# A change to a kernel

A Trainium2 kernel in Tile for eight cores. Each change is traced through the code before it is run; then its result is given, and at the end why.

## The inputs

From the reference program:

~~~python
D_MODEL = 2048
BATCH = 1
SEQ = 512
DEPTH = 1
GDN_HEADS = 8
GDN_DK = 128
GDN_DV = 128
GDN_CONV = 4
GDN_CHUNK = 64
GDN_QK = GDN_HEADS * GDN_DK
GDN_V = GDN_HEADS * GDN_DV
GDN_CONV_CH = 2 * GDN_QK + GDN_V
SWA_HEADS = 16
SWA_KV_HEADS = 4
SWA_HEAD_DIM = 64
SWA_WINDOW = 128
SWA_BLOCK = 128
SWA_Q = SWA_HEADS * SWA_HEAD_DIM
SWA_KV = SWA_KV_HEADS * SWA_HEAD_DIM
REL_BUCKETS = 32
REL_MAX_DIST = 128
EPS = 1e-6
IN_SPLITS = (GDN_QK, GDN_QK, GDN_V, GDN_V, GDN_HEADS, GDN_HEADS,
             SWA_Q, SWA_KV, SWA_KV, SWA_Q, D_MODEL, D_MODEL)
IN_COLS = sum(IN_SPLITS)
kernel_name = "hybrid_gdn_swa_gated_merge_block"
_first_inputs = setup_float32
_narrow_inputs = setup_float32
~~~

The reference program's inputs, by name, type and shape, before any split over the cores:

~~~text
x: bfloat16 [1, 512, 2048]
c: bfloat16 [1, 2048]
w_ada: bfloat16 [1, 2048, 6144]
b_ada: bfloat16 [1, 6144]
norm_gain: bfloat16 [1, 2048]
w_in: bfloat16 [1, 2048, 10768]
conv_w: bfloat16 [1, 4, 3072]
a_log: bfloat16 [1, 8]
dt_bias: bfloat16 [1, 8]
gdn_norm_gain: bfloat16 [1, 128]
q_norm_gain: bfloat16 [1, 64]
k_norm_gain: bfloat16 [1, 64]
sinks: bfloat16 [1, 16]
rel_bias: bfloat16 [32, 16]
w_branch_gdn: bfloat16 [1, 1024, 2048]
w_branch_swa: bfloat16 [1, 1024, 2048]
w_out: bfloat16 [1, 2048, 2048]
~~~

## The kernel

This version passes the check below.

~~~python
import math
import numpy as np
import ml_dtypes
import concourse.bass as bass
import concourse.tile as tile
from concourse import mybir
BF = mybir.dt.bfloat16
F32 = mybir.dt.float32
ACT = mybir.ActivationFunctionType
OP = mybir.AluOpType
AX = mybir.AxisListType
GROUPS = [list(range(8))]
NEG = -1e30
EPS = 1e-6
def input_shard_spec():
    return {}
def _bucket(d):
    if d < 16:
        return d
    return min(16 + int(math.log(d / 16.0) / math.log(8.0) * 16), 31)
def _consts():
    p = np.arange(128)
    parts, off, n = {}, {}, 0
    def add(name, a):
        nonlocal n
        parts[name] = a.astype(np.float32)
        off[name] = (n, n + a.shape[1])
        n += a.shape[1]
    add("id", np.eye(128))
    add("anti", np.eye(128)[::-1])
    add("tri", p[:, None] <= p[None, :])
    add("ones", np.ones((128, 128)))
    add("blk", (p[:, None] // 64 == p[None, :] // 64) / 64.0)
    add("mean", np.full((128, 128), 1 / 128.0))
    dup = np.zeros((128, 128))
    dup[np.arange(64), np.arange(64)] = 1
    dup[np.arange(64), 64 + np.arange(64)] = 1
    add("dup", dup)
    sc = np.zeros((128, 128))
    sc[0::32, :] = 1
    add("selq", sc)
    for k in range(7):
        s = 1 << k
        j, i = p[:, None], p[None, :]
        m = (j // (2 * s) == i // (2 * s)) & ((j & s) == 0) & ((i & s) != 0)
        add("lv%d" % k, m.astype(np.float32))
    oh = np.zeros((34, 384))
    for m in range(384):
        d = 255 - m
        if 0 <= d < 128:
            oh[_bucket(d), m] = 1
        else:
            oh[32:34, m] = NEG
    arr = np.concatenate([parts[k] for k in off], axis=1)
    return arr.astype(ml_dtypes.bfloat16), off, oh.astype(ml_dtypes.bfloat16)
def _sel():
    s = np.zeros((8, 128, 2), np.float32)
    for r in range(8):
        for j in range(4):
            s[r, 32 * j + r, 0] = 1
            s[r, 32 * j + 8 + r, 1] = 1
    return s
def kernel(tc, ins, outs):
    nc = tc.nc
    I = ins
    carr, coff, oarr = _consts()
    cdram = nc.inline_tensor(carr, name="constbf")
    sdram = nc.inline_tensor(_sel(), name="constsel")
    odram = nc.inline_tensor(oarr, name="constoh")
    pid = nc.partition_id()
    ds = bass.ds
    w_in = I["w_in"].rearrange("l (k p) c -> p (l k) c", p=128)
    wav = I["w_ada"].rearrange("l (k p) c -> p (l k) c", p=128)
    xv = I["x"].rearrange("b (t p) c -> p (b t) c", p=128)
    SYNC = mybir.DependencyInfo(mybir.DependencyClass.Sync, mybir.DependencyReason.DATA)
    LN2 = math.log(2.0)
    def after(a, b, why):
        tc.add_manual_dep(a.ins, b.ins.name, SYNC, reason=why)
    with (
        tc.sbuf_pool(name="sb", bufs=1) as sb,
        tc.sbuf_pool(name="wk", bufs=2) as wk,
        tc.psum_pool(name="pj", bufs=2) as pj,
        tc.psum_pool(name="gp", bufs=4) as gp,
        tc.psum_pool(name="sp", bufs=2) as sp,
        tc.tile_pool(name="dr", bufs=1, space=bass.MemoryType.DRAM) as dr,
        tc.manual_schedule(engines={mybir.EngineType.Activation, mybir.EngineType.SP, mybir.EngineType.PE, mybir.EngineType.DVE}),
    ):
        def S(name, shape, dt=BF, tag=None):
            return sb.tile(shape, dt, name=name, tag=tag or name)
        def W2(name, shape, dt=BF, tag=None, bufs=None):
            return wk.tile(shape, dt, name=name, tag=tag or name, bufs=bufs)
        clk = {"pe": 0.0, "act": 0.0, "dve": 0.0, "pool": 0.0}
        avail, freed, last, rings = {}, {}, {}, {}
        def nm_(ap):
            return ap.tensor.name
        def ready(x):
            if isinstance(x, (int, float)):
                return clk["pe"] + x
            return max(avail.get(nm_(x), 0.0), freed.get(nm_(x), 0.0))
        def run(eng, cost, outs_, ins_):
            t = max([clk[eng]] + [avail.get(nm_(a), 0.0) for a in ins_] + [freed.get(nm_(a), 0.0) for a in outs_])
            e = t + cost
            clk[eng] = e
            for a in outs_:
                avail[nm_(a)] = max(avail.get(nm_(a), 0.0), e + 0.15)
            for a in list(outs_) + list(ins_):
                last[nm_(a)] = max(last.get(nm_(a), 0.0), e + 0.15)
        def setav(ap, t):
            avail[nm_(ap)] = t
        def lane(n):
            x = 1
            for q in n.shape[1:]:
                x *= q
            return x
        def isap(x):
            return isinstance(x, bass.AP)
        class Eng:
            def __init__(self, e, key):
                self.e, self.key = e, key
            def preload_act_table_set(self, n):
                clk["act"] += 1.3
                return self.e.preload_act_table_set(n)
            def dma_start(self, **kw):
                return self.e.dma_start(**kw)
            def __getattr__(self, name):
                f = getattr(self.e, name)
                def call(*a, **kw):
                    o = [x for k, x in kw.items() if k in ("out", "accum_out") and isap(x)]
                    i = [x for k, x in kw.items() if k not in ("out", "accum_out") and isap(x)]
                    aps = [x for x in a if isap(x)]
                    if "out" not in kw:
                        o.append(aps[0])
                        aps = aps[1:]
                    i += aps
                    n = max(lane(x) for x in o + i) if name == "tensor_reduce" or "accum_out" in kw else lane(o[0])
                    if self.key == "act":
                        c = 0.1 + n * 0.00085 + (0.1 if "accum_out" in kw else 0)
                    elif self.key == "dve":
                        psum = any(nm_(x) in rings.get("psum", ()) for x in o + i)
                        f32 = any(x.dtype == F32 for x in o + i if lane(x) > 8)
                        c = 0.07 + n * (0.00105 if psum or f32 or name == "tensor_reduce" else 0.00055)
                    else:
                        c = 0.1 + n * 0.0021
                    run(self.key, c, o, i)
                    return f(*a, **kw)
                return call
        V, A, G, T = Eng(nc.vector, "dve"), Eng(nc.scalar, "act"), Eng(nc.gpsimd, "pool"), nc.tensor
        def ptile(pool, tag, bufs, name, shape, dt):
            t = pool.tile(list(shape), dt, name=name, tag=tag)
            ring = rings.setdefault(tag, [])
            if len(ring) >= bufs:
                freed[nm_(t[:])] = last.get(ring[-bufs], 0.0)
            ring.append(nm_(t[:]))
            rings.setdefault("psum", set()).add(nm_(t[:]))
            return t
        def PJ(name, shape=(128, 512), dt=F32):
            return ptile(pj, "pj", 2, name, shape, dt)
        def GP(name, shape=(128, 512), dt=F32):
            return ptile(gp, "gp", 4, name, shape, dt)
        def SP(name, shape=(128, 512), dt=F32):
            return ptile(sp, "sp", 2, name, shape, dt)
        def MM(out, lhsT, rhs, start=True, stop=True, **kw):
            run("pe", max(lane(rhs) * 0.000417 * (4 if rhs.dtype == F32 else 1), 0.065), [out], [lhsT, rhs])
            return T.matmul(out, lhsT=lhsT, rhs=rhs, start=start, stop=stop, **kw)
        def TR(out, in_, ident):
            run("pe", 0.07, [out], [in_])
            return T.transpose(out, in_, ident)
        cst = S("cst", [128, carr.shape[1]])
        def C(name):
            a, b = coff[name]
            return cst[:, a:b]
        rA = S("rA", [64, 128])
        rB = S("rB", [16, 128])
        scal = S("scal", [1, 4])
        wada = [S("wada%d" % i, [128, 8, 512], tag="B%d" % i) for i in range(2)]
        bgrow = S("bgrow", [1, 256])
        xp = S("xp", [64, 2048], tag="wbs")
        sel = S("sel", [128, 2], F32)
        relb = S("relb", [32, 2])
        oh = S("oh", [32, 384])
        mk = S("mk", [2, 384])
        epsc = S("epsc", [128, 1], F32)
        cactp = S("cactp", [128, 16, 32])
        wab = S("wab", [128, 16, 32])
        onef = S("onef", [128, 128], F32)
        D = nc.sync.dma_start
        A.preload_act_table_set("natural_log_exp_and_others")
        V.memset(epsc[:], EPS)
        V.memset(cactp[:], 0.0)
        V.memset(rB[:], 0.0)
        V.memset(wab[:], 0.0)
        V.memset(onef[:], 1.0)
        D(out=rA[0:16, :], in_=I["c"].rearrange("o (k p) -> (o k) p", p=128))
        A.dma_start(out=cst[:, 0:128], in_=cdram[:, 0:128])
        D(out=xp[:], in_=I["x"][0, ds(pid * 64, 64), :])
        A.dma_start(out=rA[16:32, :], in_=I["norm_gain"].rearrange("o (k p) -> (o k) p", p=128))
        A.dma_start(out=rA[32:64, :], in_=I["b_ada"][:, 0:4096].rearrange("o (k p) -> (o k) p", p=128))
        wpieces = (0, 4, 8, 12, 14, 16)
        for a, b in zip(wpieces, wpieces[1:]):
            D(out=wada[a // 8][:, a % 8:a % 8 + b - a, :], in_=wav[:, a:b, ds(pid * 512, 512)])
        A.dma_start(out=oh[:], in_=odram[0:32, :])
        A.dma_start(out=mk[:], in_=odram[32:34, :])
        A.dma_start(out=rB[12:13, :], in_=I["gdn_norm_gain"][:, :])
        A.dma_start(out=rB[13:14, 0:64], in_=I["q_norm_gain"][:, :])
        A.dma_start(out=rB[13:14, 64:128], in_=I["q_norm_gain"][:, :])
        A.dma_start(out=rB[14:15, 0:64], in_=I["k_norm_gain"][:, :])
        G.dma_start(out=relb[:], in_=I["rel_bias"][:, ds(pid * 2, 2)])
        for s in range(3):
            G.dma_start(out=rB[4 * s:4 * s + 4, :], in_=I["conv_w"][0, :, ds(pid * 128 + 1024 * s, 128)])
        G.dma_start(out=scal[:, 0:1], in_=I["a_log"][:, ds(pid, 1)])
        G.dma_start(out=scal[:, 1:2], in_=I["dt_bias"][:, ds(pid, 1)])
        G.dma_start(out=scal[:, 2:4], in_=I["sinks"][:, ds(pid * 2, 2)])
        idb = C("id")
        ps = SP("ps_rA", (128, 64), BF)
        TR(ps[:], rA[:], idb[0:64, 0:64])
        cA = S("cA", [128, 64], F32)
        V.tensor_copy(out=cA[:], in_=ps[:])
        ec = S("ec", [128, 16], F32)
        V.tensor_scalar(out=ec[:], in0=cA[:, 0:16], scalar1=-60.0, scalar2=None, op0=OP.max)
        A.activation(ec[:], ec[:], ACT.Exp, scale=-1.0)
        ssx = S("ssx", [64, 4], F32)
        jx = S("jx", [64, 2048], tag="wbg")
        A.activation(jx[:, 0:1088], xp[:, 0:1088], ACT.Square, accum_out=ssx[:, 0:1])
        V.tensor_scalar(out=ec[:], in0=ec[:], scalar1=1.0, scalar2=None, op0=OP.add)
        V.reciprocal(ec[:], ec[:])
        V.tensor_mul(out=cactp[:, :, 0], in0=cA[:, 0:16], in1=ec[:])
        V.scalar_tensor_tensor(out=jx[:, 1088:2048], in0=xp[:, 1088:2048], scalar=1.0, in1=xp[:, 1088:2048], op0=OP.mult, op1=OP.mult, accum_out=ssx[:, 1:2])
        V.tensor_add(out=ssx[:, 2:3], in0=ssx[:, 0:1], in1=ssx[:, 1:2])
        A.activation(ssx[:, 3:4], ssx[:, 2:3], ACT.Ln, scale=1.0 / 2048, bias=epsc[0:64, :])
        A.activation(ssx[:, 3:4], ssx[:, 3:4], ACT.Exp, scale=-0.5)
        V.tensor_scalar(out=xp[:, 0:1024], in0=xp[:, 0:1024], scalar1=ssx[:, 3:4], scalar2=None, op0=OP.mult)
        V.tensor_scalar(out=xp[:, 1024:2048], in0=xp[:, 1024:2048], scalar1=ssx[:, 3:4], scalar2=None, op0=OP.mult)
        pada = GP("ps_ada", (128, 128))
        def ada_mm(k0, k1):
            for k in range(k0, k1):
                for j in range(4):
                    MM(pada[32 * j:32 * j + 32, :], cactp[:, k, :], wada[k // 8][:, k % 8, 128 * j:128 * j + 128], start=k == 0, stop=k == 15, tile_position=(0, 32 * j))
        ada_mm(0, 4)
        xT = S("xT", [128, 16, 64])
        ps = [SP("ps_xT0", (128, 8, 64), BF), GP("ps_xT1", (128, 8, 64), BF)]
        for k in range(16):
            TR(ps[k // 8][:, k % 8, :], xp[:, k * 128:(k + 1) * 128], idb[0:64, 0:64])
        V.tensor_copy(out=xT[:, 0:8, :], in_=ps[0][:])
        A.copy(xT[:, 8:16, :], ps[1][:])
        ada_mm(4, 16)
        adar = S("adar", [128, 2, 128])
        V.tensor_copy(out=adar[:, 0, :], in_=pada[:])
        V.tensor_sub(out=adar[:, 1, :], in0=pada[:], in1=adar[:, 0, :])
        xg = [S("xg%d" % i, [128, 8, 256], tag="A%d" % i) for i in range(4)]
        adag = S("adag", [32, 256])
        with tc.collective(replica_groups=GROUPS, shared_outs=[t[:] for t in xg] + [adag[:]], sems=5, stream="x") as cc:
            def bx(i):
                return cc.remote_dma_broadcast_einops(xg[i][:], xT[:, 4 * i:4 * i + 4, :].rearrange("p k t -> p (k t)"), remote_sem=cc.sems[i], repeat="R p f -> S p R f")
            incs = [bx(0), bx(1)]
            inca = cc.remote_dma_broadcast_einops(adag[:], adar[0:128:32, :, :].rearrange("p h f -> p (h f)"), remote_sem=cc.sems[4], repeat="R p f -> S (R p) f")
            incs += [bx(2), bx(3)]
            trig = list(cc.triggers)
            cc.wait_inc(cc.sems[4], inca, acquire=[adag[:]])
            for i in range(4):
                cc.wait_inc(cc.sems[i], incs[i], acquire=[xg[i][:]])
        WT = {}
        def load_w(name, offs, pieces=1, gates=None):
            w = S("w_" + name, [128, 16, sum(n for _, n in offs)])
            kp = 16 // pieces
            for p_ in range(pieces):
                o = 0
                for off, n in offs:
                    d = D(out=w[:, p_ * kp:(p_ + 1) * kp, o:o + n], in_=w_in[:, p_ * kp:(p_ + 1) * kp, ds(off, n)])
                    if gates is not None:
                        after(d, gates[p_], "weights behind the first exchange")
                    o += n
            WT[name] = w
        NB = 128 * 8
        kvh = pid // 2
        load_w("kv", [(kvh * 64 + 5136, 64), (kvh * 64 + 5392, 64)], pieces=2, gates=[trig[1], trig[4]])
        load_w("qb", [(pid * 128 + 4112, 128)], pieces=2)
        D(out=cst[:, 128:NB], in_=cdram[:, 128:NB])
        load_w("k", [(pid * 128 + 1024, 128)])
        load_w("q", [(pid * 128, 128)])
        D(out=wab[:, :, 0:16], in_=w_in[:, :, 4096:4112])
        D(out=sel[:], in_=sdram[ds(pid, 1), :, :].rearrange("o p c -> p (o c)"))
        D(out=cst[:, NB:], in_=cdram[:, NB:])
        load_w("v", [(pid * 128 + 2048, 128)])
        load_w("zb", [(pid * 128 + 5648, 128)])
        load_w("za", [(pid * 128 + 3072, 128)])
        load_w("gb", [(pid * 256 + 8720, 256)])
        load_w("ga", [(pid * 256 + 6672, 256)])
        wbs = S("wbs", [128, 8, 256])
        D(out=wbs[:], in_=I["w_branch_swa"].rearrange("l (k p) c -> p (l k) c", p=128)[:, :, ds(pid * 256, 256)])
        wbg = S("wbg", [128, 8, 256])
        D(out=wbg[:], in_=I["w_branch_gdn"].rearrange("l (k p) c -> p (l k) c", p=128)[:, :, ds(pid * 256, 256)])
        wga = [S("wga%d" % i, [128, 8, 256], tag="w_" + "kq"[i]) for i in range(2)]
        for i in range(2):
            D(out=wga[i][:], in_=wav[:, 8 * i:8 * i + 8, ds(pid * 256 + 4096, 256)])
        D(out=bgrow[:], in_=I["b_ada"][:, ds(pid * 256 + 4096, 256)])
        wo = [S("wo%d" % i, [128, 8, 256], tag="w_" + ("kv", "qb")[i]) for i in range(2)]
        for i in range(2):
            D(out=wo[i][:], in_=I["w_out"].rearrange("l (k p) c -> p (l k) c", p=128)[:, 8 * i:8 * i + 8, ds(pid * 256, 256)])
        xo = S("xo", [128, 4, 256])
        D(out=xo[:], in_=xv[:, :, ds(pid * 256, 256)])
        pf = SP("pf", (2, 384))
        MM(pf[:], relb[:, :], oh[:])
        Fs = S("Fs", [2, 384])
        V.tensor_add(out=Fs[:], in0=pf[:], in1=mk[:])
        Fd = dr.tile([2, 384], BF, name="Fd")
        G.dma_start(out=Fd[:], in_=Fs[:])
        Br = S("Br", [128, 2, 256])
        fa = Fd[:]
        G.dma_start(out=Br[:], in_=bass.AP(fa.tensor, fa.offset, [[1, 128], [384, 2], [1, 256]]))
        ps = GP("ps_adac", (128, 32))
        MM(ps[:], adag[:, 0:128], idb[0:32, 0:32], start=True, stop=False)
        MM(ps[:], adag[:, 128:256], idb[0:32, 0:32], start=False, stop=True)
        adac = S("adac", [128, 32], F32)
        V.tensor_tensor(out=adac[:], in0=ps[:], in1=cA[:, 32:64], op=OP.add)
        ac = S("ac", [128, 16], F32)
        V.scalar_tensor_tensor(out=ac[:], in0=adac[:, 16:32], scalar=1.0, in1=cA[:, 16:32], op0=OP.add, op1=OP.mult)
        hTs = [S("hT%d" % i, [128, 8, 512], tag="C%d" % i) for i in range(2)]
        for k in range(16):
            src = xg[k // 4][:, :, (k % 4) * 64:(k % 4) * 64 + 64]
            dst = hTs[k // 8][:, k % 8, :].rearrange("p (r t) -> p r t", r=8)
            if k in (1, 4, 7, 10, 14):
                A.activation(dst, src, ACT.Identity, scale=ac[:, k:k + 1], bias=adac[:, k:k + 1])
            else:
                V.tensor_scalar(out=dst, in0=src, scalar1=ac[:, k:k + 1], scalar2=adac[:, k:k + 1], op0=OP.mult, op1=OP.add)
        ps = GP("ps_rB", (128, 16), BF)
        TR(ps[:], rB[:], idb[0:16, 0:16])
        cols = S("cols", [128, 16], F32)
        V.tensor_copy(out=cols[:], in_=ps[:])
        ps = SP("ps_scal", (128, 4))
        scalf = S("scalf", [1, 4], F32)
        V.tensor_copy(out=scalf[:], in_=scal[:])
        MM(ps[:], onef[0:1, :], scalf[:])
        scb = S("scb", [128, 4], F32)
        V.tensor_copy(out=scb[:], in_=ps[:])
        eal = S("eal", [128, 1], F32)
        A.activation(eal[:], scb[:, 0:1], ACT.Exp)
        gq = S("gq", [128, 1], F32)
        V.tensor_scalar(out=gq[:], in0=cols[:, 13:14], scalar1=0.125, scalar2=None, op0=OP.mult)
        gh = S("gh", [128, 1], F32)
        V.tensor_scalar(out=gh[:], in0=cols[:, 12:13], scalar1=0.5, scalar2=None, op0=OP.mult)
        idf = S("idf", [128, 128], F32)
        trif = S("trif", [128, 128], F32)
        selqf = S("selqf", [128, 128], F32)
        diag = S("diag", [128, 12, 128])
        for j in (4, 5, 6, 7, 0, 1, 2, 3):
            V.tensor_scalar(out=diag[:, j, :], in0=idb, scalar1=cols[:, j:j + 1], scalar2=None, op0=OP.mult)
        V.tensor_copy(out=idf[:], in_=idb)
        for j in (8, 9, 10, 11):
            G.tensor_scalar(out=diag[:, j, :], in0=idb, scalar1=cols[:, j:j + 1], scalar2=None, op0=OP.mult)
        G.tensor_copy(out=trif[:], in_=C("tri"))
        G.tensor_copy(out=selqf[:], in_=C("selq"))
        done = set()
        def proj(ps, name, c0=0, t0=0, t1=512):
            w = WT[name]
            setav(w[:], arrive.get(name, 0.0))
            yield [ps[:], w[:]]
            for k in range(16):
                MM(ps[:], w[:, k, c0:c0 + 128], hTs[k // 8][:, k % 8, t0:t1], start=k == 0, stop=k == 15)
                yield []
        R = {}
        th = [S("th%d" % i, [128, 2, 512], F32, tag="A%d" % i) for i in range(2)]
        zs = [S("zs%d" % i, [128, 512]) for i in range(2)]
        oo = [S("oo%d" % i, [128, 512]) for i in range(2)]
        def filler():
            for name in ("kv", "qb"):
                ps = PJ("pj_" + name)
                yield from proj(ps, name)
                R[name] = S("raw_" + name, [128, 512])
                A.copy(R[name][:], ps[:])
                done.add(name)
            for name in "kq":
                yield from rawproj(name)
            pab = PJ("pab")
            for kk in range(4):
                for j in range(4):
                    k = 4 * kk + j
                    MM(pab[32 * j:32 * j + 32, :], wab[:, k, :], hTs[k // 8][:, k % 8, :], start=kk == 0, stop=kk == 3, tile_position=(0, 32 * j))
            abp = S("abp", [128, 512], F32)
            A.copy(abp[:], pab[:])
            R["ab"] = abp
            done.add("abd")
            yield from rawproj("v")
            yield from zgate(1, "zb")
            done.add("zb")
            yield from zgate(0, "za")
            done.add("za")
            yield from ggate(1, "gb", 0, 512)
            yield from ggate(0, "ga", 0, 256)
            done.add("ga0")
            yield from gate_row()
            yield from wait("y0")
            yield from ggate(0, "ga", 256, 512)
            done.add("ga1")
        def rawproj(name):
            ps = PJ("pj_" + name)
            yield from proj(ps, name)
            raw = S("raw_" + name, [128, 515])
            V.memset(raw[:, 0:3], 0.0)
            (A.copy if name == "v" else V.tensor_copy)(raw[:, 3:515], ps[:])
            R[name] = raw
            done.add(name)
        def zgate(i, name):
            ps = PJ("pj_" + name)
            yield from proj(ps, name)
            e = W2("e_" + name, [128, 512], F32, "e_z", bufs=1)
            A.activation(e[:], ps[:], ACT.Tanh, scale=0.5)
            V.scalar_tensor_tensor(out=zs[i][:], in0=e[:], scalar=1.0, in1=ps[:], op0=OP.add, op1=OP.mult)
        def ggate(i, name, t0, t1):
            for m in range(2):
                ps = PJ("pj_" + name, (128, t1 - t0))
                yield from proj(ps, name, 128 * m, t0, t1)
                A.activation(th[i][:, m, t0:t1], ps[:], ACT.Tanh, scale=0.5)
        gbc = S("gbc", [128, 256], F32)
        def gate_row():
            ps = PJ("ps_gate", (128, 256))
            for kk in range(4):
                for j in range(4):
                    k = 4 * kk + j
                    MM(ps[32 * j:32 * j + 32, :], cactp[:, k, :], wga[k // 8][:, k % 8, :], start=kk == 0, stop=kk == 3, tile_position=(0, 32 * j))
                    yield []
            gr = S("gr", [128, 256], F32)
            V.tensor_scalar(out=gr[:], in0=ps[:], scalar1=0.5, scalar2=None, op0=OP.mult)
            bgf = S("bgf", [1, 256], F32)
            V.tensor_scalar(out=bgf[:], in0=bgrow[:], scalar1=0.5, scalar2=None, op0=OP.mult)
            ps = PJ("ps_gbc", (128, 256))
            yield [gr[:]]
            MM(ps[:], selqf[:], gr[:], start=True, stop=False)
            MM(ps[:], onef[0:1, :], bgf[:], start=False, stop=True)
            V.tensor_copy(out=gbc[:], in_=ps[:])
        mx = S("mx", [128, 2, 4], F32)
        sm_ = S("smx", [128, 2, 4], F32)
        es = S("es", [128, 2, 4], F32)
        nm = S("nm", [128, 2, 4], F32)
        pr = S("pr", [128, 2, 4, 256], tag="pr")
        PT = S("PT", [128, 2, 4, 256], tag="PT")
        og = [S("og%d" % i, [128, 8, 512], tag="B%d" % i) for i in range(2)]
        def wait(key):
            while key not in done:
                yield 0.2
        def swa():
            def qknorm(ps, rows_n, gcol, name):
                sq = S("sq_" + name, [rows_n, 512])
                A.activation(sq[:], ps[0:rows_n, :], ACT.Square)
                pm_ = SP("pms_" + name, (rows_n, 512))
                yield [sq[:], pm_[:]]
                MM(pm_[:], C("blk")[0:rows_n, 0:rows_n], sq[:])
                l = W2("l_" + name, [rows_n, 512], F32, "lnt")
                A.activation(l[:], pm_[:], ACT.Ln, bias=epsc[0:rows_n, :])
                A.activation(l[:], l[:], ACT.Exp, scale=-0.5)
                o = S("n_" + name, [rows_n, 512])
                V.scalar_tensor_tensor(out=o[:], in0=ps[0:rows_n, :], scalar=gcol, in1=l[:], op0=OP.mult, op1=OP.mult)
                R["n" + name] = o
            yield from wait("kv")
            kvb = R["kv"]
            yield from qknorm(R["kv"], 64, cols[0:64, 14:15], "k")
            yield [kvb[:]]
            pv = SP("pv", (128, 4, 128), BF)
            for n in range(4):
                TR(pv[:, n, :], kvb[:, n * 128:(n + 1) * 128], idb)
            vtok = S("vtok", [128, 4, 64])
            A.mul(vtok[:], pv[:, :, 64:128], 0.5)
            pd = SP("pdup")
            yield [R["nk"][:], pd[:]]
            MM(pd[:], C("dup")[0:64, :], R["nk"][:])
            kd2 = S("kd2", [128, 512])
            V.tensor_copy(out=kd2[:], in_=pd[:])
            yield from wait("qb")
            yield from qknorm(R["qb"], 128, gq[:], "q")
            qn = R["nq"]
            done.add("swanorm")
            yield from wait("texp")
            yield [qn[:], kd2[:]]
            def piece(b2, h):
                pl = SP("pl%d%d" % (b2, h), (128, 2, 256))
                yield [pl[:]]
                for i in range(2):
                    n = 2 * b2 + i
                    lo_ = 0 if n else 128
                    k0 = (n - 1) * 128 + lo_
                    MM(pl[:, i, lo_:256], C("anti"), Br[:, h, lo_:256], start=True, stop=False)
                    MM(pl[:, i, lo_:256], qn[64 * h:64 * h + 64, n * 128:(n + 1) * 128], kd2[64 * h:64 * h + 64, k0:(n + 1) * 128], start=False, stop=True)
                if b2 == 0:
                    V.tensor_reduce(out=mx[:, h, 0:1], in_=pl[:, 0, 128:256], axis=AX.X, op=OP.max)
                    V.tensor_reduce(out=mx[:, h, 1:2], in_=pl[:, 1, :], axis=AX.X, op=OP.max)
                else:
                    V.tensor_reduce(out=mx[:, h, 2:4], in_=pl[:], axis=AX.X, op=OP.max)
                c2 = slice(2 * b2, 2 * b2 + 2)
                V.tensor_scalar(out=nm[:, h, c2], in0=mx[:, h, c2], scalar1=scb[:, 2 + h:3 + h], scalar2=-1.0, op0=OP.max, op1=OP.mult)
                V.tensor_scalar(out=es[:, h, c2], in0=nm[:, h, c2], scalar1=scb[:, 2 + h:3 + h], scalar2=None, op0=OP.add)
                for i in range(2):
                    n = 2 * b2 + i
                    lo_ = 0 if n else 128
                    A.activation(pr[:, h, n, lo_:256], pl[:, i, lo_:256], ACT.Exp, bias=nm[:, h, n:n + 1], accum_out=sm_[:, h, n:n + 1])
                A.activation(es[:, h, c2], es[:, h, c2], ACT.Exp)
            def norm(b2):
                c2 = slice(2 * b2, 2 * b2 + 2)
                V.tensor_add(out=es[:, :, c2], in0=es[:, :, c2], in1=sm_[:, :, c2])
                V.reciprocal(es[:, :, c2], es[:, :, c2])
                for h in range(2):
                    for n in (2 * b2, 2 * b2 + 1):
                        lo_ = 0 if n else 128
                        V.tensor_scalar(out=pr[:, h, n, lo_:256], in0=pr[:, h, n, lo_:256], scalar1=es[:, h, n:n + 1], scalar2=None, op0=OP.mult)
            for b2 in range(2):
                yield from piece(b2, 0)
                yield from piece(b2, 1)
                norm(b2)
            yield [pr[:]]
            ob = S("ob", [128, 512])
            pob = SP("pob")
            for n in range(4):
                b0 = 0 if n else 1
                ptp = SP("ptp", (128, 2, 256), BF)
                yield [ptp[:]]
                for h in range(2):
                    for b in range(b0, 2):
                        TR(ptp[:, h, b * 128:(b + 1) * 128], pr[:, h, n, b * 128:(b + 1) * 128], idb)
                A.copy(PT[:, :, n, b0 * 128:256], ptp[:, :, b0 * 128:256])
                yield [PT[:]]
                for h in range(2):
                    for b in range(b0, 2):
                        MM(pob[64 * h:64 * h + 64, n * 128:(n + 1) * 128], vtok[:, n - 1 + b, :], PT[:, h, n, b * 128:(b + 1) * 128], start=b == b0, stop=b == 1, tile_position=(0, 64 * h))
            V.tensor_copy(out=ob[:], in_=pob[:])
            done.add("pv")
            yield from wait("zb")
            G.tensor_mul(out=oo[1][:], in0=ob[:], in1=zs[1][:])
            done.add("oo1")
        def conv_silu(name, s):
            raw = R[name]
            pc = GP("pc_" + name)
            for tap in range(4):
                MM(pc[:], diag[:, 4 * s + tap, :], raw[:, tap:tap + 512], start=tap == 0, stop=tap == 3)
            e = W2("e_" + name, [128, 512], F32, "e_silu")
            A.activation(e[:], pc[:], ACT.Tanh, scale=0.5)
            o = S("cv_" + name, [128, 512])
            V.scalar_tensor_tensor(out=o[:], in0=e[:], scalar=1.0, in1=pc[:], op0=OP.add, op1=OP.mult)
            R["c" + name] = o
        def gdn():
            yield from wait("k")
            yield from wait("swanorm")
            A.preload_act_table_set("exp_and_others")
            yield [R["k"][:]]
            conv_silu("k", 1)
            kT = R["ck"]
            sqk = S("sqk", [128, 2, 512])
            V.tensor_mul(out=sqk[:, 0, :], in0=kT[:], in1=kT[:])
            yield from wait("q")
            yield [R["q"][:]]
            conv_silu("q", 0)
            qT = R["cq"]
            V.tensor_mul(out=sqk[:, 1, :], in0=qT[:], in1=qT[:])
            A.preload_act_table_set("natural_log_exp_and_others")
            yield from wait("abd")
            done.add("gstart")
            abp = R["ab"]
            yield [abp[:]]
            ps = GP("ps_ab", (128, 4, 2))
            for n in range(4):
                MM(ps[:, n, :], abp[:, n * 128:(n + 1) * 128], sel[:])
            U8 = S("U8", [128, 8], F32)
            V.tensor_scalar(out=U8[:, 0:4], in0=ps[:, :, 1], scalar1=scb[:, 1:2], scalar2=None, op0=OP.add)
            V.tensor_scalar(out=U8[:, 4:8], in0=ps[:, :, 0], scalar1=-1.0, scalar2=None, op0=OP.mult)
            ab8 = S("ab8", [128, 8], F32)
            V.scalar_tensor_tensor(out=ab8[:], in0=U8[:], scalar=-1.0, in1=U8[:], op0=OP.mult, op1=OP.min)
            A.activation(ab8[:], ab8[:], ACT.Exp)
            A.activation(ab8[:], ab8[:], ACT.Ln, bias=1.0)
            sp8 = S("sp8", [128, 8], F32)
            V.scalar_tensor_tensor(out=sp8[:], in0=U8[:], scalar=0.0, in1=ab8[:], op0=OP.max, op1=OP.add)
            g4 = S("g4", [128, 4], F32)
            V.tensor_scalar(out=g4[:], in0=sp8[:, 0:4], scalar1=eal[:], scalar2=-1.0, op0=OP.mult, op1=OP.mult)
            yield [g4[:]]
            pg = GP("pg", (128, 8))
            MM(pg[:, 0:4], trif[:], g4[:])
            MM(pg[:, 4:8], onef[:], g4[:])
            gc = S("gc", [128, 8], F32)
            V.tensor_copy(out=gc[:], in_=pg[:])
            yield [sqk[:]]
            pn = GP("pn", (128, 8))
            for s in range(2):
                for n in range(4):
                    MM(pn[:, 4 * s + n:4 * s + n + 1], sqk[:, s, n * 128:(n + 1) * 128], C("ones")[:, 0:1])
            lnr = S("lnr", [128, 8], F32)
            A.activation(lnr[:], pn[:], ACT.Ln, scale=0.25, bias=epsc[:])
            V.tensor_scalar(out=lnr[:], in0=lnr[:], scalar1=-0.5, scalar2=-LN2, op0=OP.mult, op1=OP.add)
            ex = S("ex", [128, 24], F32)
            M, P, Q, KD, GL, LB = (ex[:, 4 * i:4 * i + 4] for i in range(6))
            V.tensor_sub(out=M, in0=lnr[:, 0:4], in1=gc[:, 0:4])
            V.tensor_add(out=P, in0=lnr[:, 0:4], in1=gc[:, 0:4])
            V.tensor_sub(out=P, in0=P, in1=sp8[:, 4:8])
            V.scalar_tensor_tensor(out=Q, in0=lnr[:, 4:8], scalar=-0.5 * math.log(128.0), in1=gc[:, 0:4], op0=OP.add, op1=OP.add)
            exx = S("exx", [128, 20], F32)
            eP, eKD, eGL, eB = exx[:, 0:4], exx[:, 8:12], exx[:, 12:16], exx[:, 16:20]
            AT = S("AT", [128, 4, 128])
            qd = S("qd", [128, 512])
            CT = [[None] * 7, [None] * 7]
            Um, Tm, LT = [None, None], [None, None], [None, None]
            def halfmask(name):
                return C(name).unsqueeze(1).to_broadcast([128, 2, 128])
            pks = []
            for x in range(2):
                pk_ = GP("pkk%d" % x, (128, 2, 128))
                for i in range(2):
                    c = slice((2 * x + i) * 128, (2 * x + i + 1) * 128)
                    MM(pk_[:, i, :], kT[:, c], kT[:, c])
                pks.append(pk_)
            yield [ex[:]]
            prs = [GP("prP%d" % x, (128, 2, 128)) for x in range(2)]
            for n in range(4):
                MM(prs[n // 2][:, n % 2, :], P[:, n:n + 1].to_broadcast([128, 128]), idf[:])
            for x in range(2):
                d = W2("dP%d" % x, [128, 2, 128], F32, "dP")
                e = W2("eL%d" % x, [128, 2, 128], F32, "eL")
                for i in range(2):
                    n = 2 * x + i
                    V.tensor_scalar(out=d[:, i, :], in0=prs[x][:, i, :], scalar1=M[:, n:n + 1], scalar2=20.0, op0=OP.add, op1=OP.min)
                A.activation(e[:], d[:], ACT.Exp)
                L = S("LT%d" % x, [128, 2, 128])
                V.tensor_mul(out=L[:], in0=pks[x][:], in1=e[:])
                for k in range(7):
                    CT[x][k] = S("CT%d%d" % (k, x), [128, 2, 128])
                V.tensor_mul(out=CT[x][0][:], in0=L[:], in1=halfmask("lv0"))
                u = W2("U%d_0" % x, [128, 2, 128], BF, "U%d" % x)
                V.tensor_sub(out=u[:], in0=halfmask("id"), in1=CT[x][0][:])
                Um[x] = u
                LT[x] = L
            for x in range(2):
                V.tensor_mul(out=CT[x][1][:], in0=LT[x][:], in1=halfmask("lv1"))
            for k in range(2, 7):
                for x in range(2):
                    (V if k == 2 else G).tensor_mul(out=CT[x][k][:], in0=LT[x][:], in1=halfmask("lv%d" % k))
            V.tensor_add(out=KD, in0=M, in1=gc[:, 4:8])
            V.tensor_copy(out=GL, in_=gc[:, 4:8])
            V.tensor_scalar(out=LB, in0=sp8[:, 4:8], scalar1=-1.0, scalar2=-LN2, op0=OP.mult, op1=OP.add)
            A.activation(exx[:], ex[:, 4:24], ACT.Exp)
            A.preload_act_table_set("exp_and_others")
            done.add("texp")
            yield [Um[0][:]]
            for x in range(2):
                pt = GP("pT%d" % x, (128, 2, 128), BF)
                for i in range(2):
                    TR(pt[:, i, :], Um[x][:, i, :], idb)
                t = W2("T%d_0" % x, [128, 2, 128], BF, "T%d" % x)
                A.copy(t[:], pt[:])
                Tm[x] = t
            yield [Tm[0][:], CT[0][1][:]]
            def level(k):
                W = [None, None]
                for x in range(2):
                    pw = GP("pw%d%d" % (k, x), (128, 2, 128))
                    for i in range(2):
                        MM(pw[:, i, :], CT[x][k][:, i, :], Tm[x][:, i, :])
                    w = W2("W%d%d" % (k, x), [128, 2, 128], BF, "W%d" % x)
                    A.copy(w[:], pw[:])
                    W[x] = w
                yield [W[0][:], Um[0][:]]
                pus = [None, None]
                for x in range(2):
                    pu = pus[x] = GP("pu%d%d" % (k, x), (128, 2, 2, 128))
                    for i in range(2):
                        if k < 6:
                            MM(pu[:, 1, i, :], Um[x][:, i, :], W[x][:, i, :])
                    for i in range(2):
                        MM(pu[:, 0, i, :], W[x][:, i, :], Um[x][:, i, :])
                if k < 6:
                    for x in range(2):
                        t = W2("T%d_%d" % (x, k), [128, 2, 128], BF, "T%d" % x)
                        V.tensor_sub(out=t[:], in0=Tm[x][:], in1=pus[x][:, 1])
                        Tm[x] = t
                for x in range(2):
                    u = W2("U%d_%d" % (x, k), [128, 2, 128], BF, "U%d" % x)
                    V.tensor_sub(out=u[:], in0=Um[x][:], in1=pus[x][:, 0])
                    Um[x] = u
                yield [Tm[0][:]] + ([CT[0][k + 1][:]] if k < 6 else [Um[0][:]])
            def decayA():
                prQ = GP("prQ", (128, 4, 128))
                dQ = W2("dQ", [128, 4, 128], F32, "dQ", bufs=1)
                eA = W2("eA", [128, 4, 128], BF, "eA", bufs=1)
                eQ = W2("eQ", [128, 4, 128], BF, "eQ", bufs=1)
                for n in range(4):
                    MM(prQ[:, n, :], Q[:, n:n + 1].to_broadcast([128, 128]), idf[:])
                for n in range(4):
                    V.tensor_scalar(out=dQ[:, n, :], in0=prQ[:, n, :], scalar1=M[:, n:n + 1], scalar2=20.0, op0=OP.add, op1=OP.min)
                A.activation(eQ[:], prQ[:], ACT.Exp)
                A.activation(eA[:], dQ[:], ACT.Exp)
                G.tensor_mul(out=qd[:], in0=qT[:], in1=eQ[:].rearrange("p n t -> p (n t)"))
                G.affine_select(out=eA[:], in_=eA[:], pattern=[[0, 4], [1, 128]], compare_op=OP.is_ge, fill=0.0, base=0, channel_multiplier=-1)
                pkq = GP("pkq", (128, 4, 128))
                yield [pkq[:]]
                for n in range(4):
                    c = slice(n * 128, (n + 1) * 128)
                    MM(pkq[:, n, :], kT[:, c], qT[:, c])
                V.tensor_mul(out=AT[:], in0=pkq[:], in1=eA[:])
            vk = S("vk", [128, 4, 256])
            kd = S("kd", [128, 4, 128])
            def bc(col):
                return col.unsqueeze(2).to_broadcast([128, 4, 128])
            yield from level(1)
            pkt = GP("pkt", (128, 4, 128), BF)
            for n in range(4):
                TR(pkt[:, n, :], kT[:, n * 128:(n + 1) * 128], idb)
            V.tensor_mul(out=vk[:, :, 128:256], in0=pkt[:], in1=bc(eP))
            for n in range(4):
                A.mul(kd[:, n, :], pkt[:, n, :], eKD[:, n:n + 1])
            yield from level(2)
            yield from decayA()
            yield from level(3)
            yield from wait("v")
            yield [R["v"][:]]
            conv_silu("v", 2)
            yield from level(4)
            yield [R["cv"][:]]
            pvt = GP("pvt", (128, 4, 128), BF)
            for n in range(4):
                TR(pvt[:, n, :], R["cv"][:, n * 128:(n + 1) * 128], idb)
            V.tensor_mul(out=vk[:, :, 0:128], in0=pvt[:], in1=bc(eB))
            yield from level(5)
            yield from level(6)
            yield [vk[:], Um[0][:], Um[1][:]]
            uw = S("uw", [128, 4, 256], tag="diag")
            for x in range(2):
                p = GP("puw%d" % x, (128, 2, 256))
                for i in range(2):
                    MM(p[:, i, :], Um[x][:, i, :], vk[:, 2 * x + i, :])
                (A.copy if x else V.tensor_copy)(uw[:, 2 * x:2 * x + 2, :], p[:])
            yield [uw[:]]
            pm = GP("pm", (128, 2, 128))
            for n in (1, 2):
                MM(pm[:, n - 1, :], uw[:, n, 128:256], kd[:, n, :])
            nM = S("nM", [128, 2, 128])
            A.mul(nM[:], pm[:], -1.0)
            pS = [GP("pS0", (128, 128))]
            MM(pS[0][:], kd[:, 0, :], uw[:, 0, 0:128])
            St = [S("St%d" % n, [128, 128]) for n in range(3)]
            V.tensor_copy(out=St[0][:], in_=pS[0][:])
            pq = GP("pq")
            for n in range(4):
                MM(pq[:, n * 128:(n + 1) * 128], uw[:, n, 128:256], AT[:, n, :])
            Qp = S("Qp", [128, 512])
            V.tensor_sub(out=Qp[:], in0=qd[:], in1=pq[:])
            yield [nM[:], St[0][:]]
            for n in range(1, 3):
                p = GP("pS%d" % n, (128, 128))
                MM(p[:], kd[:, n, :], uw[:, n, 0:128], start=True, stop=False)
                MM(p[:], nM[:, n - 1, :], St[n - 1][:], start=False, stop=True)
                V.scalar_tensor_tensor(out=St[n][:], in0=St[n - 1][:], scalar=eGL[:, n:n + 1], in1=p[:], op0=OP.mult, op1=OP.add)
                yield [St[n][:]]
            po = GP("po")
            for n in range(4):
                c = slice(n * 128, (n + 1) * 128)
                if n > 0:
                    MM(po[:, c], St[n - 1][:], Qp[:, c], start=True, stop=False)
                MM(po[:, c], uw[:, n, 0:128], AT[:, n, :], start=n == 0, stop=True)
            so = S("so", [128, 512])
            A.activation(so[:], po[:], ACT.Square)
            A.preload_act_table_set("natural_log_exp_and_others")
            yield [so[:]]
            pms = GP("pms")
            MM(pms[:], C("mean"), so[:])
            lo = W2("lo", [128, 512], F32, "lnt")
            A.activation(lo[:], pms[:], ACT.Ln, bias=epsc[:])
            A.activation(lo[:], lo[:], ACT.Exp, scale=-0.5)
            A.preload_act_table_set("exp_and_others")
            on = W2("on", [128, 512], F32, "e_silu")
            V.scalar_tensor_tensor(out=on[:], in0=po[:], scalar=gh[:], in1=lo[:], op0=OP.mult, op1=OP.mult)
            yield from wait("za")
            V.tensor_mul(out=oo[0][:], in0=on[:], in1=zs[0][:])
            done.add("oo0")
        PIECES = ((0, 256), (256, 384), (384, 512))
        acc = [S("acc%d" % m, [128, 512], F32) for m in range(2)]
        mix = [S("mix%d" % i, [128, 2, b - a]) for i, (a, b) in enumerate(PIECES)]
        fo = [S("fo%d" % n, [128, 256]) for n in range(4)]
        FG = []
        def bcast(cc, i, dst, src):
            n = cc.remote_dma_broadcast_einops(dst[:], src, remote_sem=cc.sems[i], repeat="R p f -> S p R f")
            cc.wait_inc(cc.sems[i], n, acquire=[dst[:]])
        def exchange(stream, dst, src):
            with tc.collective(replica_groups=GROUPS, shared_outs=[dst[:]], sems=1, stream=stream) as cc:
                bcast(cc, 0, dst, src)
        def tail():
            yield from wait("oo1")
            exchange("o1", og[1], oo[1][:])
            setav(og[1][:], avail[nm_(oo[1][:])] + 6.5)
            yield [og[1][:]]
            for m in range(2):
                ps = SP("y1%d" % m)
                yield [ps[:]]
                for k in range(8):
                    MM(ps[:], wbs[:, k, 128 * m:128 * m + 128], og[1][:, k, :], start=k == 0, stop=k == 7)
                    yield []
                V.scalar_tensor_tensor(out=acc[m][:], in0=th[1][:, m, :], scalar=1.0, in1=ps[:], op0=OP.add, op1=OP.mult)
            yield from wait("oo0")
            exchange("o0", og[0], oo[0][:])
            setav(og[0][:], avail[nm_(oo[0][:])] + 6.5)
            yield [og[0][:]]
            mg = [S("mg%d" % i, [128, 8, 2 * (b - a)], tag=t) for i, ((a, b), t) in enumerate(zip(PIECES, ("w_gb", "w_v", "w_zb")))]
            fg = [S("fg%d" % n, [128, 8, 256], tag=t) for n, t in enumerate(("A2", "A3", "w_za", "pr"))]
            FG.extend(fg)
            for i, (a, b) in enumerate(PIECES):
                yield from wait("ga0" if i == 0 else "ga1")
                for m in range(2):
                    ps = GP("y0%d%d" % (i, m), (128, b - a))
                    yield [ps[:]]
                    for k in range(8):
                        MM(ps[:], wbg[:, k, 128 * m:128 * m + 128], og[0][:, k, a:b], start=k == 0, stop=k == 7)
                    tt = W2("ty%d%d" % (i, m), [128, b - a], F32, "ty")
                    V.scalar_tensor_tensor(out=tt[:], in0=th[0][:, m, a:b], scalar=1.0, in1=ps[:], op0=OP.add, op1=OP.mult)
                    V.tensor_add(out=mix[i][:, m, :], in0=tt[:], in1=acc[m][:, a:b])
                exchange("m%d" % i, mg[i], mix[i][:].rearrange("p m t -> p (m t)"))
                setav(mg[i][:], avail[nm_(mix[i][:])] + 5.5)
                done.add("y%d" % i)
            for n in range(4):
                i = max(n - 1, 0)
                w_ = PIECES[i][1] - PIECES[i][0]
                t0 = n * 128 - PIECES[i][0]
                ps = (PJ if n % 2 == 0 else GP)("o%d" % n, (128, 256))
                yield [mg[i][:]]
                for k in range(16):
                    c0 = (k % 2) * w_ + t0
                    MM(ps[:], mg[i][:, k // 2, c0:c0 + 128], wo[k // 8][:, k % 8, :], start=k == 0, stop=k == 15)
                t = W2("tf", [128, 256], F32, "tf")
                V.tensor_mul(out=t[:], in0=ps[:], in1=gbc[:])
                V.tensor_add(out=fo[n][:], in0=t[:], in1=xo[:, n, :])
                exchange("f%d" % n, fg[n], fo[n][:])
        for e_ in clk:
            clk[e_] = 24.5
        for k in (avail, freed, last):
            k.clear()
        arrive = dict(qb=32.0, k=35.0, q=38.0, v=43.5, zb=46.5, za=49.5, gb=53.0, ga=56.0)
        streams = [[gdn(), 0.0], [swa(), 0.0], [tail(), 0.0], [filler(), 0.0]]
        while streams:
            now = clk["pe"] + 0.1
            ok = [s_ for s_ in streams if s_[1] <= now]
            s_ = ok[0] if ok else min(streams, key=lambda q: q[1])
            clk["pe"] = max(clk["pe"], s_[1])
            try:
                w_ = next(s_[0])
                s_[1] = max(map(ready, w_), default=0.0) if isinstance(w_, list) else clk["pe"] + w_
            except StopIteration:
                streams.remove(s_)
        ov = outs[0].rearrange("b (n p) (r c) -> p r (b n) c", p=128, r=8)
        for n in range(4):
            D(out=ov[:, :, n, :], in_=FG[n][:])
~~~

## The check

Each version is built for the chip and then run in the instruction-level simulator with its race detector on. The run must end, and the outputs must be finite and agree with the reference within bounds. A version can fail by a data race, a semaphore race, a deadlock, NaN or inf, wrong values, a read of memory that it has not written, or a refusal by the build. The simulator fills memory that was never written with NaN and refuses most reads of bytes that still belong to an earlier tile. Tile gives a tile its slot at its first write; tiles of one tag take their slots in the order in which the code first writes them, while other ready work may be reordered; a deadlock over slots is found when the kernel is built. The race detector takes semaphore waits and drains, with what follows from them, as order. Queue order serves between TensorE's matmuls and transposes, except in the row-tile case below; on another engine it does not order a compute instruction's write after an earlier compute instruction's read, whatever the distance. It also counts as data races, when nothing orders them, two engines on one PSUM bank and 32-partition quadrant, reads included; two matmuls from different row tiles of one tiling mode into one bank and quadrant; and two Pool instructions in which different Q7 cores both read or both write the same 16 partitions, the cores being counted from each operand's start partition. A wait on an engine's compute instruction covers its earlier compute instructions. Most reads of SBUF or PSUM bytes last written under another tensor's name are refused, padding included.

## Change 1, to the kernel above

~~~diff
--- before.py
+++ after.py
@@ -183,18 +183,22 @@
         cactp = S("cactp", [128, 16, 32])
         wab = S("wab", [128, 16, 32])
         onef = S("onef", [128, 128], F32)
+        mhalf = S("mhalf", [128, 4], F32)
         D = nc.sync.dma_start
         A.preload_act_table_set("natural_log_exp_and_others")
         V.memset(epsc[:], EPS)
+        V.memset(mhalf[:], -0.5)
         V.memset(cactp[:], 0.0)
         V.memset(rB[:], 0.0)
         V.memset(wab[:], 0.0)
         V.memset(onef[:], 1.0)
         D(out=rA[0:16, :], in_=I["c"].rearrange("o (k p) -> (o k) p", p=128))
+        NB = 128 * 8
         A.dma_start(out=cst[:, 0:128], in_=cdram[:, 0:128])
         D(out=xp[:], in_=I["x"][0, ds(pid * 64, 64), :])
         A.dma_start(out=rA[16:32, :], in_=I["norm_gain"].rearrange("o (k p) -> (o k) p", p=128))
         A.dma_start(out=rA[32:64, :], in_=I["b_ada"][:, 0:4096].rearrange("o (k p) -> (o k) p", p=128))
+        A.dma_start(out=cst[:, 128:NB], in_=cdram[:, 128:NB])
         wpieces = (0, 4, 8, 12, 14, 16)
         for a, b in zip(wpieces, wpieces[1:]):
             D(out=wada[a // 8][:, a % 8:a % 8 + b - a, :], in_=wav[:, a:b, ds(pid * 512, 512)])
@@ -270,11 +274,9 @@
                         after(d, gates[p_], "weights behind the first exchange")
                     o += n
             WT[name] = w
-        NB = 128 * 8
         kvh = pid // 2
         load_w("kv", [(kvh * 64 + 5136, 64), (kvh * 64 + 5392, 64)], pieces=2, gates=[trig[1], trig[4]])
         load_w("qb", [(pid * 128 + 4112, 128)], pieces=2)
-        D(out=cst[:, 128:NB], in_=cdram[:, 128:NB])
         load_w("k", [(pid * 128 + 1024, 128)])
         load_w("q", [(pid * 128, 128)])
         D(out=wab[:, :, 0:16], in_=w_in[:, :, 4096:4112])
@@ -385,9 +387,11 @@
             yield from zgate(0, "za")
             done.add("za")
             yield from ggate(1, "gb", 0, 512)
+            done.add("gb")
             yield from ggate(0, "ga", 0, 256)
             done.add("ga0")
             yield from gate_row()
+            done.add("gate")
             yield from wait("y0")
             yield from ggate(0, "ga", 256, 512)
             done.add("ga1")
@@ -468,7 +472,6 @@
             yield from qknorm(R["qb"], 128, gq[:], "q")
             qn = R["nq"]
             done.add("swanorm")
-            yield from wait("texp")
             yield [qn[:], kd2[:]]
             def piece(b2, h):
                 pl = SP("pl%d%d" % (b2, h), (128, 2, 256))
@@ -751,16 +754,23 @@
                 MM(po[:, c], uw[:, n, 0:128], AT[:, n, :], start=n == 0, stop=True)
             so = S("so", [128, 512])
             A.activation(so[:], po[:], ACT.Square)
-            A.preload_act_table_set("natural_log_exp_and_others")
             yield [so[:]]
-            pms = GP("pms")
-            MM(pms[:], C("mean"), so[:])
-            lo = W2("lo", [128, 512], F32, "lnt")
-            A.activation(lo[:], pms[:], ACT.Ln, bias=epsc[:])
-            A.activation(lo[:], lo[:], ACT.Exp, scale=-0.5)
-            A.preload_act_table_set("exp_and_others")
+            pms = GP("pms", (128, 4))
+            for n in range(4):
+                MM(pms[:, n:n + 1], so[:, n * 128:(n + 1) * 128], C("mean")[:, 0:1])
+            ms = S("ms", [128, 4], F32)
+            V.tensor_scalar(out=ms[:], in0=pms[:], scalar1=EPS, scalar2=None, op0=OP.add)
+            rs = S("rs", [128, 4], F32)
+            G.tensor_tensor(out=rs[:], in0=ms[:], in1=mhalf[:], op=OP.pow)
+            setav(rs[:], avail[nm_(ms[:])] + 1.0)
+            yield [rs[:]]
+            lo = GP("lo")
+            for n in range(4):
+                MM(lo[:, n * 128:(n + 1) * 128], rs[:, n:n + 1].to_broadcast([128, 128]), idf[:])
+            los = S("los", [128, 512], F32, tag="sqk")
+            A.copy(los[:], lo[:])
             on = W2("on", [128, 512], F32, "e_silu")
-            V.scalar_tensor_tensor(out=on[:], in0=po[:], scalar=gh[:], in1=lo[:], op0=OP.mult, op1=OP.mult)
+            V.scalar_tensor_tensor(out=on[:], in0=po[:], scalar=gh[:], in1=los[:], op0=OP.mult, op1=OP.mult)
             yield from wait("za")
             V.tensor_mul(out=oo[0][:], in0=on[:], in1=zs[0][:])
             done.add("oo0")
@@ -779,6 +789,7 @@
             yield from wait("oo1")
             exchange("o1", og[1], oo[1][:])
             setav(og[1][:], avail[nm_(oo[1][:])] + 6.5)
+            yield from wait("gb")
             yield [og[1][:]]
             for m in range(2):
                 ps = SP("y1%d" % m)
@@ -807,6 +818,7 @@
                 exchange("m%d" % i, mg[i], mix[i][:].rearrange("p m t -> p (m t)"))
                 setav(mg[i][:], avail[nm_(mix[i][:])] + 5.5)
                 done.add("y%d" % i)
+            yield from wait("gate")
             for n in range(4):
                 i = max(n - 1, 0)
                 w_ = PIECES[i][1] - PIECES[i][0]
~~~

### Trace

1. Hunks in order.
 - Setup: new `mhalf` [128,4] F32 with a VectorE memset. The `cst[:, 128:NB]` load moves from the SP queue to the ACT queue, with `NB = 128 * 8` set earlier.
 - Weight loads: the old `NB` and the old load are removed.
 - `filler`: flags "gb" and "gate" are added.
 - `swa`: `wait("texp")` is removed.
 - `gdn` end: the mean becomes four one-column matmuls into `pms` (128,4). EPS is added in `ms`, a Pool `pow` writes `rs`, a broadcast matmul fills PSUM `lo`, and ACT copies it into `los` under tag "sqk". Two table preloads go.
 - `tail`: waits on "gb" and "gate" are added.

2. Constants. `_consts` adds id, anti, tri, ones, blk, mean, dup, selq, then seven lv masks. The first eight take columns 0..1023, so 128:1024 holds anti through selq, and `D(out=cst[:, NB:]...)` still covers 1024..1919. No column is lost or doubled. The first reader of the moved part, `C("blk")` in `qknorm`, is written later in the code, so its dependency is on the ACT-queue DMA. `NB` still stands above its last use. Source and destination have one dtype, so a hardware queue may carry the copy.

3. Space. The kernel is dense, so the tags are summed in bytes per partition, each padded to 32.
 - Early tiles through `adag`, with B0/B1 16384, wbs and wbg 8192, and A0..A3 16384: 53472.
 - Seven 4096 weights plus `w_gb` and `w_ga` at 8192: 98528. `xo`, `Fs`, `Br`, `adac`, `ac`: 102560. C0/C1: 118944.
 - Small columns, idf/trif/selqf, diag: 123776. zs, oo, raws, abp: 135136. gbc, gr, bgf and the four statistics tiles: 138336.
 - pr, PT, sq, n, vtok, kd2, ob: 153184. cv, sqk, small gdn tiles, ex, exx: 158688. AT, qd, LT, CT: 168928.
 - vk, kd, nM, St, Qp, so: 175328. acc, mix, fo: 183520.
 - wk: e_z 2048, lnt 4096, e_silu 4096, dP 2048, eL 2048, U, T and W 6144, dQ/eA/eQ 4096, ty 2048, tf 2048, giving 212192.

 The Trainium skill's page on SBUF leaves about 208 KiB, or about 212,800, usable. `mhalf`, `ms` and `rs` add 96, for 212288. `los` needs 512*4 = 2048, exactly the size of `sqk` (2*512*2). It fits, with about 500 bytes over.

4. Does `los` take the sqk slot safely? `sqk` is last read by the `pn` matmuls, written long before `A.copy(los[:], lo[:])`. The ACT copy waits for that release and fills all 512 columns before `on` reads them. Nothing stale remains.

5. Without `wait("texp")`, does `swa` read anything that `gdn` writes before "texp"? `piece` reads `C("anti")`, `Br`, `qn`, `kd2` and `scb`. `Br` and `scb` are written before the streams start, and `qn` and `kd2` inside `swa`. The outputs `mx`, `nm`, `es`, `sm_` and `pr` belong to `swa`. For n = 0 only columns 128:256 of `pl`, `pr` and `PT` are written, and `b0 = 1` limits the later reads to the same half. For n = 1..3 the whole 256 is used. No read precedes its write.

6. The earlier `swa` means "oo1" can be reached before the filler has written `th[1]`. `V.scalar_tensor_tensor(out=acc[m][:], in0=th[1][:, m, :]...)` would then be emitted first. The new `yield from wait("gb")` sits before it, and "gb" is set after both m trips of `ggate(1, "gb", 0, 512)`. `gbc` in the final loop is guarded likewise by "gate". `th[0]` keeps "ga0" and "ga1".

7. Can the generators block each other? `filler` waits only for "y0", after setting "gb", "ga0" and "gate". `tail` sets "y0" after "oo0" and "ga0". `gdn` needs k, swanorm, q, abd, v and za. `swa` needs kv, qb and zb. There is no cycle; "texp" is simply unread.

8. PSUM slots. The sp ring serves `swa`, then y1 only after "oo1", when `pob` has been copied out; `pob` and one `ptp` use two slots, and successive `ptp` tiles release through the ACT copy. In gp, `po` stays live while `pms` and `lo` take two more; `y0` begins only after "oo0". At most three of four are live, and each release is by an instruction earlier in the code.

9. Activation tables. `swa` may now issue Exp while natural_log_exp is active; the skill's ScalarE page lists exp in both that set and exp_and_others. A filler Tanh could also fall in the Ln window if the modelled clock moves. That page states that a back-end pass puts a load before every activation that needs one, so the cost is time, not values. The final Ln is gone, so the removed preloads have no user left; Square and the copy are the remaining ACT work there.

10. Arithmetic of the new norm. `pms[t,n]` = sum over channel c of so[c, 128n+t] / 128, since every entry of mean is 1/128. `ms` adds 1e-6 and `rs` is its power -0.5. The matmul with lhsT `rs[:, n:n+1]` broadcast and rhs `idf` gives lo[m, 128n+t] = sum over k of rs[k,n]*idf[k,t] = rs[t,n]. This is the factor that the old Exp(-0.5 Ln) gave, for n = 0, 1 and 3 alike. The four start=True matmuls of `pms`, and of `lo`, go to disjoint columns of one bank; start clears bits, not data, and none accumulates.

11. Operand rules. `pow` runs on Pool with `ms`, `mhalf` and `rs` all in SBUF, so the PSUM ban is met. `mhalf` is fully written by a VectorE memset, and all shapes are [128,4]. Whether Pool accepts `OP.pow` in a tensor_tensor the Trainium skill does not say; nothing printed rules it out. `on` takes `po` from PSUM and `los` from SBUF, so only one tensor input is in PSUM. Both matmul operands of `lo` are F32; those of `pms` are BF.

12. Ordering of the Pool step: `ms` to `rs` to PE crosses engines and is tracked by tile. Its neighbours on Pool, such as the oo1 product and the CT masks, touch other tensors; all start at partition 0, so each Q7 core keeps the same partitions. The earlier o1 exchange lands in `og[1]`, tag B1, whose former tenant `wada1` was last read by `ada_mm(4, 16)`, before the first exchange.

13. Weighing. No certain fault was found. The riskiest new access is the read of `th[1]` from an earlier tail, closed by `yield from wait("gb")`. The residual doubt is the legality of Pool `pow`, which would be a build refusal. The forecast is that this version will pass.

Verdict before the run: it passes the check (chance of passing: 83 in 100).

### Result

The version passed the check.

## Why change 1 passed

A near version read memory that it had not written, or went out of bounds:

~~~text
concourse.bass_interp.WorkerFailure: Worker process crashed during simulation: 2 (exit code 1), 4 (exit code 1), 7 (exit code 1), 8 (exit code 1)
Worker 2 raised RuntimeError: Attempt to read data for sbuf tensor th1_403 (id: 67) accessed memory that's potentially conflicting with
- xg1_277 (line 89, id: 30)
(The other workers' errors are in this exception's `raised`, and on stderr.)
~~~

From that version to this one:

~~~diff
--- before.py
+++ after.py
@@ -388,7 +388,9 @@
             done.add("za")
             yield from ggate(1, "gb", 0, 512)
+            done.add("gb")
             yield from ggate(0, "ga", 0, 256)
             done.add("ga0")
             yield from gate_row()
+            done.add("gate")
             yield from wait("y0")
             yield from ggate(0, "ga", 256, 512)
@@ -788,4 +790,5 @@
             exchange("o1", og[1], oo[1][:])
             setav(og[1][:], avail[nm_(oo[1][:])] + 6.5)
+            yield from wait("gb")
             yield [og[1][:]]
             for m in range(2):
@@ -816,4 +819,5 @@
                 setav(mg[i][:], avail[nm_(mix[i][:])] + 5.5)
                 done.add("y%d" % i)
+            yield from wait("gate")
             for n in range(4):
                 i = max(n - 1, 0)
~~~

The place most easily broken is `tail`. With `wait("texp")` gone, `swa` can set "oo1" sooner, so `tail` can reach its first product while `filler` has not yet emitted `ggate(1, "gb", 0, 512)`. The product reads `in0=th[1][:, m, :]`, and `th` tiles carry tag "A%d", the slots of the `xg` tiles. A tile gets its slot at its first write. If the read of `th[1]` is emitted before the Tanh that writes it, slot A1 still holds `xg[1]`.

That is what the near version's message says: a read of `th1_403` conflicts with `xg1_277`. The lines that differ are the flags and the waits on them. `done.add("gb")` follows both m trips of `ggate`, each writing all 512 columns of its m, and `yield from wait("gb")` stands before the `acc` loop, so the writes come first in the emitted code and Tile orders the read after them.

The "gate" pair adds no order for `gbc`: `tail` already waits for "ga1" before its last loop, and `filler` sets "ga1" only after `gate_row()` has written `gbc`. No run tries a version without that pair alone (not run). The rule comes from the check's statement that a tile takes its slot at its first write, and from the message.

The trace in hindsight. The forecast was right, and step 6 decided it: it names `th[1]`, the earlier "oo1" and the wait on "gb". The near version's message bears it out.

Step 2 is false where it calls `C("blk")` in `qknorm` the first reader of the moved part: the Pool copies of `C("tri")` into `trif` and of `C("selq")` into `selqf` read it before the streams start. They too are written after the load, so its conclusion stands.

Step 8's "At most three of four are live" holds for the end of `gdn`, with `po`, `pms` and `lo`, but not for all of `gdn`: the two `pkk` and two `prP` tiles fill all four slots of gp. Releases still come from earlier code, so its conclusion stands.

Step 11 left open whether Pool takes `OP.pow`; the pass settles it for the build and simulator, not for the chip. Step 9 rested on a back-end pass that places table loads.

To carry over. When a wait is removed from one of several interleaved generators, list every tile that a consumer generator reads from another generator, and check that a flag set after the last write of the part read is awaited before the read, above all where the tile shares a tag with an earlier one.
